# A change to a kernel

A Trainium2 kernel in Tile. Each change is traced through the code before it is run; then its result is given, and at the end why.

## The inputs

From the reference program:

~~~python
D_MODEL = 1024
BATCH = 1
SEQ = 256
DEPTH = 1
CHUNK = 64
N_META = 16
Q_BLOCK = 128
HEAD_DIM = 64
N_HEADS_FOX = 8
N_HEADS_SB = 8
WIDTH_FOX = N_HEADS_FOX * HEAD_DIM
WIDTH_SB = N_HEADS_SB * HEAD_DIM
D_FF = 2816
CONV_WIDTH = 3
EPS = 1e-6
SPLIT_SIZES = (WIDTH_FOX, WIDTH_FOX, WIDTH_FOX, N_HEADS_FOX,
               WIDTH_SB, WIDTH_SB, WIDTH_SB, D_MODEL, D_MODEL)
PROJ_WIDTH = sum(SPLIT_SIZES)
SPLIT_POINTS = tuple(sum(SPLIT_SIZES[:i + 1]) for i in range(len(SPLIT_SIZES) - 1))
PLE_DIM = 256
N_DIFF_HEADS = 8
DIFF_HEAD_DIM = 64
DIFF_V_DIM = 2 * DIFF_HEAD_DIM
N_RET_HEADS = 4
RET_KEY_DIM = 128
RET_VAL_DIM = 2 * RET_KEY_DIM
D_FF_2 = 4 * D_MODEL
RET_CHUNK = 128
DIFF_QK_W = N_DIFF_HEADS * 2 * DIFF_HEAD_DIM
DIFF_V_W = N_DIFF_HEADS * DIFF_V_DIM
RET_QK_W = N_RET_HEADS * RET_KEY_DIM
RET_V_W = N_RET_HEADS * RET_VAL_DIM
D_IN = sum(IN_SPLITS)
_drawn_inputs = setup_inputs
def setup_inputs(seed=0):
    out = dict(first_inputs(seed))
    for name, value in second_inputs(seed + 1).items():
        if name != "x":
            out[name + "_2"] = value
    return out
def setup_inputs(seed=0):
    import zlib
    import numpy as np
    out = dict(_drawn_inputs(seed))
    spreads = {}
    factors = {'conv_b': 3.039,
     'g_mix_2': 5.298,
     'lam_q1_2': 200.0,
     'lam_k1_2': 5.993,
     'lam_q2_2': 40.84,
     'lam_k2_2': 23.877,
     'g_diff_sub_2': 190.3,
     'g_ret_sub_2': 37.996,
     'g_mlp_2': 13.837,
     'g_ple_2': 200.0,
     'w_ple_gate_2': 31.568,
     'p_2': 8.0,
     'w_ple_2': 8.0}
    for name, (base, spread) in spreads.items():
        noise = np.random.default_rng([zlib.crc32(name.encode()), seed]).standard_normal(out[name].shape)
        drawn = base * np.exp(spread * noise) if base else spread * noise
        out[name] = __import__('jax').numpy.asarray(drawn.astype(out[name].dtype))
    for name, factor in factors.items():
        out[name] = (out[name] * factor).astype(out[name].dtype)
    return out
~~~

## The kernel

This version passes the check below. Parts that the changes do not touch are left out, as marked.

~~~python
from contextlib import ExitStack
import numpy as np
import concourse.bass as bass
import concourse.bass_isa as bass_isa
import concourse.tile as tile
from concourse import mybir
from concourse._compat import with_exitstack
F32 = mybir.dt.float32
F32R = mybir.dt.float32r
BF16 = mybir.dt.bfloat16
AF = mybir.ActivationFunctionType
ALU = mybir.AluOpType
AX = mybir.AxisListType
PSUM = bass.MemoryType.PSUM
P = 128
D = 1024
KD = D // P
L1 = 272
T0 = 14
NQ = L1 - T0
N2 = 256
FF1 = 2816
KF1 = FF1 // P
FF2 = 4096
KF2 = FF2 // P
EPS = 1e-6
NEG = -1.0e30
# ... lines 28 to 35 stand in the diff
def f32(ap):
    return ap.bitcast(F32)
class Weights:
    def __init__(self, nc, raw, hi, lo, plan):
        self.nc, self.rawp, self.hip, self.lop = nc, raw, hi, lo
        self.plan = plan
        self.raw, self.parts = {}, {}
        self.loaded = 0
        self.units = 0
        self.todo = []
        self.at = 0
    def load(self, upto):
        while self.loaded < min(upto, 2 * len(self.plan)):
            i, half = divmod(self.loaded, 2)
            src, nk, ncol = self.plan[i]
            k0, k1 = (nk // 2, nk) if half else (0, nk // 2)
            t = self.rawp.tile([P, SLAB // 2], F32, tag="raw", name="raw")
            v = t[:, :(k1 - k0) * ncol].rearrange("p (k c) -> p k c", k=k1 - k0)
            self.nc.sync.dma_start(v, src[k0 * P:k1 * P, :].rearrange("(k p) c -> p k c", p=P))
            self.raw[self.loaded] = t
            self.loaded += 1
    def split_unit(self):
        i, half = divmod(self.units, 2)
        if i >= len(self.plan):
            return
        _, nk, ncol = self.plan[i]
# ... lines 62 to 64 left out
        hi, lo = self.parts[i]
# ... lines 66 to 72 left out
    def finish(self):
        for lo, w, hi in self.todo:
            self.nc.vector.tensor_tensor(lo, w, f32(hi), ALU.subtract)
        self.todo = []
# ... lines 77 to 83 stand in the diff
        self.finish()
    def next(self):
        i = self.at
        while self.units < 2 * (i + 1):
            self.split_unit()
            self.finish()
        self.at = i + 1
        _, nk, ncol = self.plan[i]
        hi, lo = self.parts.pop(i)
        return (hi[:, :nk * ncol].rearrange("p (k c) -> p k c", k=nk),
# ... lines 94 to 108 stand in the diff
        for g in gens:
            try:
                next(g)
                keep.append(g)
            except StopIteration:
                pass
        return keep
    def evac(self):
# ... lines 117 to 134 stand in the diff
    def drain(self):
        while self.queue or self.active:
            self.tick()
@with_exitstack
# ... lines 139 to 142 left out
):
    nc = tc.nc
    ctx.enter_context(tc.manual_schedule())
    cp = ctx.enter_context(tc.tile_pool(name="const", bufs=1))
    up = ctx.enter_context(tc.tile_pool(name="act", bufs=1))
    rawp = ctx.enter_context(tc.tile_pool(name="rawp", bufs=RAW))
    hip = ctx.enter_context(tc.tile_pool(name="hip", bufs=3))
    lop = ctx.enter_context(tc.tile_pool(name="lop", bufs=3))
    tp = ctx.enter_context(tc.tile_pool(name="tmp", bufs=2))
    sp = ctx.enter_context(tc.tile_pool(name="small", bufs=2))
    mmp = ctx.enter_context(tc.tile_pool(name="mm", bufs=4, space=PSUM))
    atp = ctx.enter_context(tc.tile_pool(name="at", bufs=4, space=PSUM))
    V, A, T, G = nc.vector, nc.scalar, nc.tensor, nc.gpsimd
    w_in, w_in_2 = w_in[0], w_in_2[0]
    plan = []
    def cols(w, c0, n, k0=0, nk=KD):
        plan.append((w[k0 * P:(k0 + nk) * P, c0:c0 + n], nk, n))
    def all_cols(w, c0, width, step=256, nk=KD):
        for c in range(c0, c0 + width, step):
# ... lines 162 to 169 stand in the diff
    all_cols(w_in, 3080, 2048)
    all_cols(w_o_fox[0], 0, D, 512, 4)
    all_cols(w_o_sb[0], 0, D, 512, 4)
    all_cols(w_out[0], 0, D)
    all_cols(w_ple[0], 0, D, 1024, 2)
    for i in range(FF1 // 256):
        cols(w_up[0], i * 256, 256)
        cols(w_up[0], FF1 + i * 256, 256)
# ... lines 178 to 184 stand in the diff
    all_cols(w_ff1[0], 0, FF2)
    for c in range(0, D, 256):
        for k in range(0, KF2, 8):
            cols(w_ff2[0], c, 256, k)
    all_cols(w_ple_gate[0], 0, D)
    ws = Weights(nc, rawp, hip, lop, plan)
    side = Side()
    def unit(tag, dtype=F32, shape=(P, KD, N2)):
        return up.tile(list(shape), dtype, tag=tag, name=tag)
    tab = cp.tile([P, 256], F32, name="tab")
    ident, ntri = tab[:, 0:128], tab[:, 128:256]
# ... lines 196 to 212 stand in the diff
        G.dma_start(grow[r0:r0 + n, 1, :], ap.rearrange("(k p) -> k p", p=P))
    for a in range(2):
        G.dma_start(grow[44 * a:44 * a + 44, 2, :], conv_w[0, a].rearrange("(k p) -> k p", p=P))
    G.dma_start(grow[0:44, 3, :], conv_w[0, 2].rearrange("(k p) -> k p", p=P))
# ... lines 217 to 220 left out
    G.dma_start(dist, table[:, 1092:1476])
    bf = cp.tile([8, 1], F32, name="bf")
    G.dma_start(bf, b_forget.rearrange("a h -> h a"))
    lamv = cp.tile([1, 4, 64], F32, name="lamv")
# ... lines 225 to 239 stand in the diff
    u7 = unit("u7", shape=(P, 2048))
    vext2 = u7[0:16, 0:1024].rearrange("p (h c) -> p h c", h=8)
    vb = u7[:, 1024:2048].rearrange("p (k c) -> p k c", k=2)
    vb2 = misc[0:16, 512:1024]
# ... lines 244 to 247 left out
    def at():
        return bank(atp, "at")
    def mm():
        return bank(mmp, "mm")
    def mul(o, a, b):
        V.tensor_tensor(o, a, b, ALU.mult)
    def add(o, a, b):
        V.tensor_tensor(o, a, b, ALU.add)
    def stt(o, a, s, b, op0=ALU.mult, op1=ALU.mult):
        V.scalar_tensor_tensor(out=o, in0=a, scalar=s, in1=b, op0=op0, op1=op1)
    def split(hi, lo, src):
        A.activation(hi, src, AF.Copy)
        V.tensor_tensor(lo, src, f32(hi), ALU.subtract)
    def split_gain(hi, lo, src, g):
        A.activation(hi, src, AF.Identity, scale=g)
        stt(lo, src, g, f32(hi), ALU.mult, ALU.subtract)
    def mm3(ps, sh, sl, mh, ml, first, last):
        T.matmul(ps, sh, mh, start=first, stop=False)
        T.matmul(ps, sh, ml, start=False, stop=False)
        T.matmul(ps, sl, mh, start=False, stop=last)
    def feat_tile(ps, W, c, m, X, k, kx, s0, n, first, last):
        mm3(ps[:m, :n], W[0][:, k, c:c + m], W[1][:, k, c:c + m],
            X[0](kx)[:, s0:s0 + n], X[1](kx)[:, s0:s0 + n], first, last)
    def chunks(hi, lo):
        return (lambda k: hi[:, k, :]), (lambda k: lo[:, k, :])
    def rstd_narrow(ss, rows, c, invn, cap=False):
# ... lines 274 to 278 left out
            keep = sp.tile([P, 16], F32, tag="nk", name="nk")[:rows, :c]
# ... lines 280 to 289 left out
        A.activation(y0, y0, AF.Exp, scale=-0.5)
        stt(t, y0, -0.5, y0)
        mul(t, t, v)
        stt(y, t, 1.5, y0, ALU.add, ALU.mult)
# ... lines 294 to 302 stand in the diff
                     start=True, stop=True)
    def tp_tile(tag, n):
        if tag == "acc":
            return tp.tile([P, NQ], F32, tag="acc", name="acc", bufs=2)[:, :n]
        if n <= L1:
            return tp.tile([P, L1], F32, tag="s", name=tag, bufs=8)[:, :n]
        return tp.tile([P, 418], F32, tag="b", name=tag, bufs=7)[:, :n]
    def period(gen=None):
        ws.start()
        side.evac()
        if gen is not None:
# ... lines 314 to 345 stand in the diff
                W = ws.next()
                nk = min(8, kall - k0)
                for t in range(2):
                    for k in range(nk):
                        feat_tile(pss[t], W, t * P, P, X, k, k0 + k, 0, n,
                                  k0 + k == 0, k0 + k == kall - 1)
                    period(evac(pss[t], 2 * g + t) if k0 + nk == kall else None)
    R = cp.tile([P, KD, NQ], F32, name="R")
# ... lines 354 to 370 stand in the diff
        junk = unit("u3", shape=(P, D))
        A.activation(junk, htok[:, 0, :], AF.Square, accum_out=ss0[:, 0:1])
        A.activation(junk, htok[:, 1, :], AF.Square, accum_out=ss0[:, 1:2])
        A.activation(junk[0:16], htok2[0:16, :], AF.Square, accum_out=ss0[0:16, 2:3])
        y = rstd_narrow(ss0, P, 3, 1.0 / D)
        yield
        ps = at()
        bcast(ps, y, TOK1)
        A.activation(rb, ps[:, :L1], AF.Copy)
        A.activation(rb8, ps[:, T0:L1], AF.Copy, scale=0.125)
# ... lines 381 to 383 left out
        ps = at()
# ... lines 385 to 388 left out
        V.tensor_scalar(out=gc[:, 40:41], in0=gc[:, 40:41], scalar1=1.0 - LAM_INIT, scalar2=None,
                        op0=ALU.mult)
        yield
    G_MIX, G_DIFF, G_RET, G_MLP, G_PLE, G_FIN = 32, 40, 41, 49, 57, 65
    CW, CB = (73, 117, 161), 205
    def g1(i):
        return gc[:, i:i + 1]
    u4 = unit("u4", shape=(P, KD, L1))
    u5 = unit("u5", shape=(P, KD, L1))
    qa, ka = u4[:, 0:4, 0:NQ], u4[:, 4:8, :]
    qb, kb = u5[:, 0:4, 0:NQ], u5[:, 4:8, :]
    rbq = rb[:, T0:L1]
    Oh = Ol = None
# ... lines 402 to 419 left out
    def ev_f(ps):
# ... lines 421 to 423 left out
        V.tensor_scalar(out=nx, in0=nx, scalar1=-1.0, scalar2=bf, op0=ALU.mult, op1=ALU.subtract)
        A.activation(t, nx, AF.Abs)
        A.activation(t, t, AF.Exp, scale=-1.0)
        A.activation(t, t, AF.Ln, bias=1.0)
        yield
        stt(nx, nx, 0.0, t, ALU.max, ALU.add)
        V.tensor_tensor_scan(out=t, data0=nx, data1=nx, initial=0.0, op0=ALU.add, op1=ALU.bypass)
# ... lines 431 to 436 left out
        V.tensor_copy(ccol[0:16, 2, :], pt[0:16, 16:24])
    def ev_k(k):
        def go(ps, c):
# ... lines 440 to 450 stand in the diff
        T.matmul(S[:, 0:418], identb, maskb[:, m, :], start=True, stop=False, skip_group_check=True)
        k, q = k[r:r + 64, c, :], q[r:r + 64, c, :]
        T.matmul(S[:, 0:258], k[:, 0:128], q, start=False, stop=False, skip_group_check=True)
        T.matmul(S[:, 258:402], k[:, 128:256], q[:, 114:258], start=False, stop=False,
                 skip_group_check=True)
        T.matmul(S[0:16, 402:418], k[:, 256:272], q[:, 242:258], start=False, stop=True,
                 skip_group_check=True)
    pair = {}
    def fox(h):
# ... lines 460 to 464 left out
        V.tensor_scalar(out=m, in0=S[:, 0:258], scalar1=ccol[:, 0, h:h + 1], scalar2=None, op0=ALU.add)
# ... lines 466 to 470 left out
        yield
        e = tp_tile("e", 418)
        stt(e[:, 0:258], S[:, 0:258], ccol[:, 0, h:h + 1], mx, ALU.add, ALU.subtract)
# ... lines 474 to 480 stand in the diff
        T.matmul(ps[:, 114:258], vext[:, 1, h, :], e[:, 258:402], start=False, stop=False,
                 skip_group_check=True)
        T.matmul(ps[:, 242:258], vext2[:, h, :], e[0:16, 402:418], start=False, stop=True,
                 skip_group_check=True)
# ... lines 485 to 496 left out
    def sbk(h):
        c, r = h // 2, 64 * (h % 2)
        S = at()
        scores(S, 1, kb, qb, c, r)
        yield
        a = tp_tile("e", 418)
# ... lines 503 to 511 stand in the diff
                     skip_group_check=True)
# ... lines 513 to 519 stand in the diff
        hs = slice(h * 64, h * 64 + 64)
        T.matmul(ps[r:r + 64, 0:258], vb[:, 0, hs], e[:, 0:258], start=True, stop=False,
                 skip_group_check=True)
        T.matmul(ps[r:r + 64, 114:258], vb[:, 1, hs], e[:, 258:402], start=False, stop=False,
                 skip_group_check=True)
        T.matmul(ps[r:r + 64, 242:258], vb2[:, hs], e[0:16, 402:418], start=False, stop=True,
                 skip_group_check=True)
        if r:
# ... lines 528 to 570 stand in the diff
    xh = unit("xh", F32R, (P, KD, L1))
    xl = unit("xl", F32R, (P, KD, L1))
    X1 = chunks(xh, xl)
    def ev_mix(ps, j):
        t = tp_tile("t", NQ)
        mul(t, ps[:, :NQ], gb[:, j, :])
        add(t, t, ga[:, j, :])
# ... lines 578 to 602 stand in the diff
            ps = at()
            for t in range(2):
# ... lines 605 to 663 stand in the diff
    conv = {}
    def ev_conv(ps, j):
        g, i = divmod(j, 2)
# ... lines 667 to 679 left out
            return
        yield
        mul(t, t, conv.pop(f))
# ... lines 683 to 696 stand in the diff
    rbk = up.tile([P, N2], F32, tag="rbC", name="rbk")
    nlam = cp.tile([P, 1], F32, name="nlam")
    q2 = unit("u0")
    k2 = unit("u1")
    va = unit("u2", shape=(P, 2, D))
    u3 = unit("u3")
    qr, kr = u3[:, 0:4, :], u3[:, 4:8, :]
    vr = unit("u4", shape=(P, 2, D))
    yr = unit("u7")
    ya = None
    def lam_task():
# ... lines 708 to 710 left out
        V.tensor_reduce(out=s[:, 0:2], in_=t, axis=AX.X, op=ALU.add)
        A.activation(s[:, 0:2], s[:, 0:2], AF.Exp)
        V.tensor_tensor(s[:, 2:3], s[:, 1:2], s[:, 0:1], ALU.subtract)
        V.tensor_scalar(out=s[:, 3:4], in0=s[:, 2:3], scalar1=-LAM_INIT, scalar2=None, op0=ALU.add)
        yield
# ... lines 716 to 740 stand in the diff
        al = tp_tile("al", 384)
        A.activation(al, dist, AF.Copy, scale=float(2.0 ** -(h + 1)))
        S = [at(), at()]
# ... lines 744 to 760 left out
        V.reciprocal(rs, st[:, 4:8])
        V.tensor_scalar(out=rs[:, 2:4], in0=rs[:, 2:4], scalar1=nlam, scalar2=None, op0=ALU.mult)
        for t, (a, b) in enumerate(((0, 128), (128, 384))):
# ... lines 764 to 807 stand in the diff
        S = at()
        T.matmul(S[:, 0:256], kr[:, h, 0:128], qr[:, h, :], start=True, stop=True)
        T.matmul(S[:, 256:384], kr[:, h, 128:256], qr[:, h, 128:256], start=True, stop=True)
# ... lines 811 to 814 left out
        ps = at()
        for e in range(2):
            vs = slice(h * 256 + e * P, h * 256 + (e + 1) * P)
            o = e * 256
            T.matmul(ps[:, o:o + 256], vr[:, 0, vs], s[:, 0:256], start=True, stop=False,
                     skip_group_check=True)
            T.matmul(ps[:, o + 128:o + 256], vr[:, 1, vs], s[:, 256:384], start=False, stop=True,
                     skip_group_check=True)
        yield
        A.activation(yr[:, 2 * h:2 * h + 2, :].rearrange("p a c -> p (a c)"), ps, AF.Copy)
# ... lines 825 to 925 stand in the diff
        A.activation(t, ps[:, :N2], AF.Relu)
        hi, lo = gh[j // 8][:, j % 8, :], gl[j // 8][:, j % 8, :]
        mul(t, t, t)
# ... lines 929 to 951 stand in the diff
    def ev_ple_gate(ps, j):
        t = tp_tile("t", NQ)[:, :N2]
        r = Rx[:, j, :]
        mul(t, ps[:, :N2], rb5)
        A.activation(t, t, AF.Sigmoid)
        yield
# ... lines 958 to 977 stand in the diff
                        op0=ALU.mult)
        nc.sync.dma_start(out[0, i * P:(i + 1) * P, :], yo[:, i, :])
def _table():
# ... lines 981 to 1000 left out
def kernel(**inputs):
# ... lines 1002 to 1008 left out
    for name in _INS:
        a = np.ascontiguousarray(inputs[name])
        arrays[f"in_{name}_dram"] = a
        args.append(nc.dram_tensor(f"in_{name}_dram", a.shape, _mybir.dt.from_np(a.dtype), kind="ExternalInput").ap())
    for i, (shape, dtype) in enumerate(_OUTS):
        dt = _mybir.dt.from_np(np.dtype(dtype))
        args.append(nc.dram_tensor(f"out_{i}_dram", shape, dt, kind="ExternalOutput").ap())
# ... lines 1016 to 1019 left out
~~~

## The check

Each version is built for the chip and then run in the instruction-level simulator with its race detector on. The run must end, and the outputs must be finite and agree with the reference within bounds. A version can fail by a data race, a semaphore race, a deadlock, NaN or inf, wrong values, a read of memory that it has not written, or a refusal by the build. The simulator fills memory that was never written with NaN and refuses most reads of bytes that still belong to an earlier tile. Tile gives a tile its slot at its first write; tiles of one tag take their slots in the order in which the code first writes them, while other ready work may be reordered; a deadlock over slots is found when the kernel is built.

## Change 1, to the kernel above

~~~diff
--- before.py
+++ after.py
@@ -28,8 +28,10 @@
 BIG = 2.0 ** 120
 LAM_INIT = 0.2
 SLAB = 8 * 264
+EXP_LN = "natural_log_exp_and_others"
 AHEAD = 2
 RAW = 5
+WARM = 10
 TOK1 = ((0, 128), (128, 128), (256, 16))
 TOKQ = ((0, 86), (86, 86), (172, 86))
 TOK2 = ((0, 128), (128, 128))
@@ -77,7 +79,7 @@
         self.load(self.units + RAW)
     def start(self, n=None):
         lead = self.units - 2 * self.at
-        for _ in range(min(2 * AHEAD - lead, n or (2 if lead < 2 * AHEAD - 1 else 1))):
+        for _ in range(min(2 * AHEAD - lead, n or (2 if lead < 2 else 1))):
             self.split_unit()
     def pump(self, n=None):
         self.start(n)
@@ -94,15 +96,12 @@
                 lo[:, :nk * ncol].rearrange("p (k c) -> p k c", k=nk))
 class Side:
     def __init__(self):
-        self.evacs = []
-        self.first = []
-        self.active = []
-        self.queue = []
-        self.gap = 0
+        self.evacs, self.first = [], []
+        self.active, self.queue = [], []
         self.clock = 0
-        self.last = -99
-    def add(self, gen):
-        self.queue.append(gen)
+        self.due = 0
+    def add(self, gen, gap=2.0):
+        self.queue.append((gen, gap))
     @staticmethod
     def step(gens):
         keep = []
@@ -117,18 +116,16 @@
         self.first = self.step(self.first)
         keep = []
         for stage, g in sorted(self.evacs, key=lambda e: e[0]):
-            try:
-                next(g)
+            if self.step([g]):
                 keep.append((stage + 1, g))
-            except StopIteration:
-                pass
         self.evacs = keep
-    def tick(self, width=4, gap=2):
+    def tick(self):
         self.clock += 1
         self.active = self.step(self.active)
-        if self.queue and len(self.active) < width and self.clock - self.last >= gap:
-            self.last = self.clock
-            self.active += self.step([self.queue.pop(0)])
+        if self.queue and self.clock >= self.due:
+            g, gap = self.queue.pop(0)
+            self.due = max(self.due + gap, self.clock + gap - 0.75)
+            self.active += self.step([g])
     def flush(self):
         while self.evacs:
             self.evac()
@@ -162,8 +159,8 @@
             cols(w, c, step, 0, nk)
     cols(w_in, 1024, 256)
     cols(w_in, 1280, 264)
-    all_cols(w_in, 512, 512)
-    all_cols(w_in, 0, 512)
+    for c in (512, 0, 768, 256):
+        cols(w_in, c, 256)
     all_cols(w_in, 2056, 512)
     all_cols(w_in, 1544, 512)
     all_cols(w_in, 2568, 512)
@@ -178,7 +175,13 @@
     for c in range(0, D, 256):
         for k in range(0, KF1, 8):
             cols(w_down[0], c, 256, k, min(8, KF1 - k))
-    all_cols(w_in_2, 0, 8192)
+    cols(w_in_2, 0, 256)
+    cols(w_in_2, D, 256)
+    all_cols(w_in_2, 2 * D, D)
+    for c in range(256, D, 256):
+        cols(w_in_2, c, 256)
+        cols(w_in_2, D + c, 256)
+    all_cols(w_in_2, 3 * D, 5 * D)
     all_cols(w_br_diff[0], 0, D)
     all_cols(w_br_ret[0], 0, D)
     all_cols(w_out_2[0], 0, D)
@@ -196,17 +199,20 @@
     misc = unit("ple", shape=(P, 2048))
     grow = misc[:, 0:512].rearrange("p (a c) -> p a c", a=4)
     gc = cp.tile([P, 256], F32, name="gc")
-    nc.sync.dma_start(tab, table[:, 0:256])
-    nc.sync.dma_start(grow[0:32, 0, :], norm_gains[0].rearrange("a (k p) -> (a k) p", p=P))
-    ws.load(2)
     htok = unit("u0", shape=(P, 2, D))
     htok2 = unit("u1", shape=(P, D))
     x0 = x[0]
+    half = D // 2
     A.dma_start(htok[0:16, 0, :], meta)
-    A.dma_start(htok[16:128, 0, :], x0[0:112, :])
-    A.dma_start(htok[:, 1, :], x0[112:240, :])
+    nc.sync.dma_start(htok[16:128, 0, :half], x0[0:112, :half])
+    A.dma_start(htok[:, 1, :half], x0[112:240, :half])
+    nc.sync.dma_start(tab, table[:, 0:256])
     A.dma_start(htok2[0:16, :], x0[240:256, :])
+    nc.sync.dma_start(htok[16:128, 0, half:], x0[0:112, half:])
+    A.dma_start(htok[:, 1, half:], x0[112:240, half:])
+    nc.sync.dma_start(grow[0:32, 0, :], norm_gains[0].rearrange("a (k p) -> (a k) p", p=P))
     ws.load(RAW)
+    A.preload_act_table_set(EXP_LN)
     for r0, ap in ((0, g_mix[0]), (8, g_diff[0]), (9, g_ret[0].rearrange("h (a p) -> (h a p)", p=P)),
                    (17, g_mlp[0]), (25, g_ple[0]), (33, g_final)):
         n = ap.shape[0] // P
@@ -225,15 +231,9 @@
     for i, ap in enumerate((lam_q1, lam_q2, lam_k1, lam_k2)):
         G.dma_start(lamv[:, i, :], ap)
     ones = cp.tile([P, P], F32, name="ones")
-    V.memset(ones, 1.0)
     nones = cp.tile([P, P], F32, name="nones")
-    V.memset(nones, -1.0)
-    epsb = cp.tile([P, 1], F32, name="epsb")
-    V.memset(epsb, EPS)
     ss0 = cp.tile([P, 3], F32, name="ss0")
-    V.memset(ss0, 1.0)
     ccol = cp.tile([P, 3, 8], F32, name="ccol")
-    V.memset(ccol, 0.0)
     identb = cp.tile([P, P], BF16, name="identb")
     maskb = cp.tile([P, 2, 418], BF16, name="maskb")
     vext = unit("u6", shape=(P, 2, 8, P))
@@ -294,9 +294,20 @@
         if cap:
             mul(y, y, keep)
         return y
-    def col_sums(ps, sq, toks, first=True, last=True):
-        for i, (t0, n) in enumerate(toks):
-            T.matmul(ps[:n, i:i + 1], sq[:, t0:t0 + n], ones[:, 0:1], start=first, stop=last)
+    class Sums:
+        def __init__(self, toks, count=KD):
+            self.toks, self.left, self.ps = toks, count, None
+        def add(self, sq):
+            first = self.ps is None
+            if first:
+                self.ps = at()
+            self.left -= 1
+            for i, (t0, n) in enumerate(self.toks):
+                T.matmul(self.ps[:n, i:i + 1], sq[:, t0:t0 + n], ones[:, 0:1],
+                         start=first and i == 0, stop=self.left == 0, skip_group_check=True)
+        def rstd(self, invn=1.0 / D):
+            rows = max(n for _, n in self.toks)
+            return rstd_narrow(self.ps[:rows, :len(self.toks)], rows, len(self.toks), invn)
     def bcast(ps, y, toks):
         for i, (t0, n) in enumerate(toks):
             T.matmul(ps[:, t0:t0 + n], y[0:n, i:i + 1].to_broadcast([n, P]), ident[0:n, 0:n],
@@ -314,32 +325,55 @@
             side.evacs.append((0, gen))
         side.tick()
         ws.finish()
-    def tiles_of(n):
-        for _ in range(n):
+    def feat_tiles(slabs, X, s0, n):
+        for _ in range(slabs):
             W = ws.next()
             for c in range(0, W[0].shape[2] - W[0].shape[2] % P, P):
-                yield W, c
-    def linear(slabs, X, s0, n, nk, evac, wave=0, stats=None):
-        it = enumerate(tiles_of(slabs))
+                yield lambda ps, k, nk, W=W, c=c: feat_tile(
+                    ps, W, c, P, X, k, k, s0, n, k == 0, k == nk - 1)
+    def token_tiles(slabs, X):
+        for _ in range(slabs):
+            W = ws.next()
+            for t in range(2):
+                yield lambda ps, k, nk, W=W, ts=slice(t * P, (t + 1) * P): mm3(
+                    ps[:, 0:256], X[0](k)[:, ts], X[1](k)[:, ts], W[0][:, k, :], W[1][:, k, :],
+                    k == 0, k == nk - 1)
+    def linear(tiles, nk, evac, wave=0, make=None, sums=None, after=None, settle=9):
+        j = 0
         if wave:
-            side.flush()
-            got = [next(it) for _ in range(wave)]
+            for _ in range(settle):
+                if side.evacs:
+                    side.evac()
+            got = [next(tiles) for _ in range(wave)]
             pss = [mm() for _ in got]
-            for k in range(nk):
-                for ps, (j, (W, c)) in zip(pss, got):
-                    feat_tile(ps, W, c, P, X, k, k, s0, n, k == 0, k == nk - 1)
-            if stats is not None:
-                side.first = side.step([stats])
-            for ps, (j, _) in zip(pss, got):
+            sqs = []
+            for k in range(nk + 1):
+                if make is not None:
+                    sqs.append(make(k))
+                if k:
+                    for ps, f in zip(pss, got):
+                        f(ps, k - 1, nk)
+                    if sums is not None and k > 1:
+                        sums.add(sqs[k - 2])
+                if k == nk - 2:
+                    side.flush()
+            if sums is not None:
+                sums.add(sqs[nk - 1])
+            if after is not None:
+                side.first = side.step([after])
+            for ps in pss:
                 side.evacs.append((0, evac(ps, j)))
                 side.tick()
                 ws.pump()
-        for j, (W, c) in it:
+                j += 1
+        for f in tiles:
             ps = mm()
             for k in range(nk):
-                feat_tile(ps, W, c, P, X, k, k, s0, n, k == 0, k == nk - 1)
+                f(ps, k, nk)
             period(evac(ps, j))
+            j += 1
     def deep(groups, kall, X, n, evac):
+        side.flush()
         for g in range(groups):
             pss = [mm(), mm()]
             for k0 in range(0, kall, 8):
@@ -354,17 +388,39 @@
     xh = unit("xh", F32R, (P, KD, L1))
     xl = unit("xl", F32R, (P, KD, L1))
     X1 = chunks(xh, xl)
-    ps = at()
-    T.transpose(ps[:, 0:32], grow[0:32, 0, :], ident[0:32, 0:32])
-    A.activation(gc[:, 0:32], ps[:, 0:32], AF.Copy)
-    for k in range(KD):
+    zb = cp.tile([P, 512], BF16, name="zb")
+    V.memset(zb, 0.0)
+    ps = mm()
+    for _ in range(WARM):
+        T.matmul(ps, zb[:, 0:P], zb, start=True, stop=True)
+    V.memset(ones, 1.0)
+    V.memset(nones, -1.0)
+    V.memset(ss0, 1.0)
+    V.memset(ccol, 0.0)
+    gps = at()
+    T.transpose(gps[:, 0:32], grow[0:32, 0, :], ident[0:32, 0:32])
+    A.activation(gc[:, 0:32], gps[:, 0:32], AF.Copy)
+    def head_transpose(k):
         ps = at()
         ks = slice(k * P, (k + 1) * P)
         T.transpose(ps[:, 0:128], htok[:, 0, ks], ident)
         T.transpose(ps[:, 128:256], htok[:, 1, ks], ident)
         T.transpose(ps[:, 256:272], htok2[0:16, ks], ident[0:16, 0:16])
-        split_gain(xh[:, k, :], xl[:, k, :], ps[:, 0:L1], gc[:, k:k + 1])
-        A.activation(R[:, k, :], ps[:, T0:L1], AF.Copy)
+        return ps
+    heads = {}
+    def head_make(k):
+        if k == 0:
+            for i in range(3):
+                heads[i] = head_transpose(i)
+        if k + 3 < KD:
+            heads[k + 3] = head_transpose(k + 3)
+        if k < KD:
+            ps = heads.pop(k)
+            split_gain(xh[:, k, :], xl[:, k, :], ps[:, 0:L1], gc[:, k:k + 1])
+            A.activation(R[:, k, :], ps[:, T0:L1], AF.Copy)
+            if k in (0, 3, 5, 7):
+                ws.split_unit()
+                ws.finish()
     rb = up.tile([P, L1], F32, tag="rbA", name="rb")
     rb8 = up.tile([P, NQ], F32, tag="rbB", name="rb8")
     def first_stats():
@@ -440,11 +496,11 @@
             mul(k[:, c, :], ps[:, :L1], rb)
             yield
         return go
-    def ev_q(q, task):
+    def ev_q(q, task, gap):
         def go(ps, c):
             mul(q[:, c, :], ps[:, :NQ], rb8)
-            side.add(task(2 * c))
-            side.add(task(2 * c + 1))
+            side.add(task(2 * c), gap)
+            side.add(task(2 * c + 1), gap)
             yield
         return go
     def scores(S, m, k, q, c, r):
@@ -474,7 +530,6 @@
         stt(e[:, 258:402], S[:, 258:402], ccol[:, 1, h:h + 1], mx[:, 114:258], ALU.add, ALU.subtract)
         stt(e[:, 402:418], S[:, 402:418], ccol[:, 2, h:h + 1], mx[:, 242:258], ALU.add, ALU.subtract)
         A.activation(e, e, AF.Exp)
-        yield
         ps = at()
         T.matmul(ps[:, 0:258], vext[:, 0, h, :], e[:, 0:258], start=True, stop=False,
                  skip_group_check=True)
@@ -503,9 +558,7 @@
         A.activation(a, S[:, 0:418], AF.Abs)
         A.activation(a, a, AF.Exp, scale=-1.0)
         A.activation(a, a, AF.Ln, bias=1.0)
-        yield
         stt(a, S[:, 0:418], 0.0, a, ALU.max, ALU.add)
-        yield
         for o0, o1, l, i0 in ((0, 258, ntri, 0), (258, 402, ntri, 258), (402, 418, ntri, 402),
                               (114, 258, nones, 258), (242, 258, nones, 402), (386, 402, nones, 402)):
             T.matmul(S[:, o0:o1], l, a[:, i0:i0 + o1 - o0], start=False, stop=True,
@@ -513,7 +566,6 @@
         yield
         e = tp_tile("p", 418)
         A.activation(e, S[:, 0:418], AF.Exp)
-        yield
         if r == 0:
             pair["s"] = at()
         ps = pair["s"]
@@ -528,43 +580,56 @@
             yield
             split(Oh[:, 4 + c, :], Ol[:, 4 + c, :], ps[:, 0:258])
     def va_phase():
-        j = 0
+        W = None
         for i in range(2):
-            W = ws.next()
-            for c in range(0, 256, P):
-                ps = mm()
-                for k in range(KD):
-                    feat_tile(ps, W, c, P, X1, k, k, 0, L1, k == 0, k == KD - 1)
-                if j == 0:
-                    side.first = side.step([first_stats()])
-                    side.evacs.append((0, ev_v(ps, j, True)))
-                    side.add(set_up())
-                    ws.pump()
-                else:
-                    period(ev_v(ps, j, True))
-                j += 1
+            units = ws.units
+            W = W2 = None
+            if i == 0:
+                pss = [mm(), mm()]
+                for k in range(KD + 1):
+                    head_make(k)
+                    if k == 0:
+                        W = ws.next()
+                    if k:
+                        for c in range(2):
+                            feat_tile(pss[c], W, c * P, P, X1, k - 1, k - 1, 0, L1, k == 1, k == KD)
+                side.first = side.step([first_stats()])
+                side.add(set_up())
+                for c in range(2):
+                    side.evacs.append((0, ev_v(pss[c], c, True)))
+            else:
+                W = ws.next()
+                for c in range(2):
+                    ps = mm()
+                    for k in range(KD):
+                        feat_tile(ps, W, c * P, P, X1, k, k, 0, L1, k == 0, k == KD - 1)
+                    period(ev_v(ps, 2 + c, True))
         ps = mm()
         for k in range(KD):
             feat_tile(ps, W, 256, 8, X1, k, k, 0, L1, k == 0, k == KD - 1)
         period(ev_f(ps))
+    def at_offset(evac, j0):
+        return lambda ps, j: evac(ps, j + j0)
     va_phase()
-    linear(2, X1, 0, L1, KD, ev_k(ka))
     Oh = unit("u2", F32R, (P, KD, NQ))
     Ol = unit("u3", F32R, (P, KD, NQ))
-    linear(2, X1, T0, NQ, KD, ev_q(qa, fox))
-    linear(2, X1, 0, L1, KD, ev_k(kb))
-    linear(2, X1, T0, NQ, KD, ev_q(qb, sbk))
-    linear(2, X1, 0, L1, KD, lambda ps, c: ev_v(ps, c, False))
+    for i in (0, 2):
+        linear(feat_tiles(1, X1, 0, L1), KD, at_offset(ev_k(ka), i))
+        linear(feat_tiles(1, X1, T0, NQ), KD, at_offset(ev_q(qa, fox, 2.0), i))
+    linear(feat_tiles(2, X1, 0, L1), KD, ev_k(kb))
+    linear(feat_tiles(2, X1, T0, NQ), KD, ev_q(qb, sbk, 1.5))
+    linear(feat_tiles(2, X1, 0, L1), KD, lambda ps, c: ev_v(ps, c, False))
     ga = unit("u0", shape=(P, KD, NQ))
     gb = unit("u1", shape=(P, KD, NQ))
     def ev_gate(ps, j):
         mul((ga if j < 8 else gb)[:, j % 8, :], ps[:, :NQ], rbq)
         yield
-    linear(8, X1, T0, NQ, KD, ev_gate)
+    linear(feat_tiles(8, X1, T0, NQ), KD, ev_gate)
     side.flush()
     side.drain()
     A.activation(ga, ga, AF.Sigmoid)
     A.activation(gb, gb, AF.Sigmoid)
+    A.preload_act_table_set(EXP_LN)
     def ev_fox(ps, j):
         mul(ga[:, j, :], ps[:, :NQ], ga[:, j, :])
         yield
@@ -578,25 +643,21 @@
         A.activation(xh[:, j, 0:NQ], t, AF.Copy)
         yield
         V.tensor_tensor(xl[:, j, 0:NQ], t, f32(xh[:, j, 0:NQ]), ALU.subtract)
-    linear(2, chunks(Oh, Ol), 0, NQ, 4, ev_fox)
-    linear(2, (lambda k: Oh[:, 4 + k, :], lambda k: Ol[:, 4 + k, :]), 0, NQ, 4, ev_mix)
+    OB = (lambda k: Oh[:, 4 + k, :]), (lambda k: Ol[:, 4 + k, :])
+    linear(feat_tiles(2, chunks(Oh, Ol), 0, NQ), 4, ev_fox)
+    linear(feat_tiles(2, OB, 0, NQ), 4, ev_mix)
     ptok = unit("u4", shape=(P, 2, 256))
     G.dma_start(ptok, p_2[0, 0].rearrange("(t p) c -> p t c", p=P))
     ph = unit("u5", F32R, (P, 2, N2))
     pl = unit("u6", F32R, (P, 2, N2))
     raw = unit("u7", shape=(P, KD, NQ))
-    accs = {}
-    def ev_raw(n, key):
+    def ev_raw(n, sums):
         def go(ps, j):
+            sq = tp_tile("sq", n)
+            A.activation(sq, ps[:, :n], AF.Square)
             A.activation(raw[:, j, 0:n], ps[:, :n], AF.Copy)
-            if j == 0:
-                accs[key] = tp_tile("acc", NQ)
-                A.activation(accs[key][:, :n], ps[:, :n], AF.Square)
-            else:
-                sq = tp_tile("sq", NQ)
-                A.activation(sq[:, :n], ps[:, :n], AF.Square)
-                add(accs[key][:, :n], accs[key][:, :n], sq[:, :n])
-            yield
+            yield
+            sums.add(sq)
         return go
     def p_prep():
         for k in range(2):
@@ -605,59 +666,66 @@
                 T.transpose(ps[:, t * P:(t + 1) * P], ptok[:, t, k * P:(k + 1) * P], ident)
             yield
             split(ph[:, k, :], pl[:, k, :], ps[:, 0:N2])
-    side.flush()
     side.add(p_prep())
-    linear(4, X1, 0, NQ, KD, ev_raw(NQ, "m"), wave=3)
-    side.flush()
-    def narrow(acc, toks, invn=1.0 / D):
-        ps = at()
-        col_sums(ps, acc, toks)
-        rows = max(n for _, n in toks)
-        return rstd_narrow(ps[:rows, :len(toks)], rows, len(toks), invn)
+    sm = Sums(TOKQ)
+    linear(feat_tiles(4, X1, 0, NQ), KD, ev_raw(NQ, sm), wave=3)
+    side.drain()
     ple = unit("ple")
-    def ev_ple(ps, j):
-        A.activation(ple[:, j, :], ps[:, :N2], AF.Copy)
-        yield
-    def residual(acc, toks, off, n, gout, gnext, key):
+    def residual(sums, toks, off, n, gout, gnext, fill=None):
         ws.pump(4)
-        y = narrow(acc, toks)
-        side.drain()
-        if key == "h1":
-            linear(1, chunks(ph, pl), 0, N2, 2, ev_ple)
+        side.evac()
+        if fill is not None:
+            fill(1)
+        side.flush()
+        y = sums.rstd()
+        if fill is not None:
+            fill(3)
         pb = at()
         bcast(pb, y, toks)
+        if fill is not None:
+            fill(4)
         hi = unit("xh", F32R, (P, KD, L1))
         lo = unit("xl", F32R, (P, KD, L1))
-        acc = accs[key] = tp_tile("acc", n)
         late = []
-        for k in range(KD + 1):
+        def make(k):
+            sq = None
             if k < KD:
                 t = tp_tile("t", n)
                 r = R[:, k, off:off + n]
                 stt(t, raw[:, k, 0:n], g1(gout + k), pb[:, :n])
                 add(r, r, t)
                 A.activation(hi[:, k, 0:n], r, AF.Identity, scale=g1(gnext + k))
-                sq = tp_tile("sq", n) if k else acc
+                sq = tp_tile("sq", n)
                 A.activation(sq, r, AF.Square)
-            for f in late:
-                f()
-            late = []
+            if late:
+                late.pop()()
             if k < KD:
-                late.append(lambda k=k, r=r: stt(lo[:, k, 0:n], r, g1(gnext + k), f32(hi[:, k, 0:n]),
-                                                 ALU.mult, ALU.subtract))
-                if k:
-                    late.append(lambda sq=sq: add(acc, acc, sq))
-        return chunks(hi, lo)
-    def next_rstd(key, toks, n, dst, box):
-        y = narrow(accs[key][:, :n], toks)
-        box["y"] = y
+                late.append(lambda: stt(lo[:, k, 0:n], r, g1(gnext + k), f32(hi[:, k, 0:n]),
+                                        ALU.mult, ALU.subtract))
+            return sq
+        return chunks(hi, lo), make
+    def next_rstd(sums, n, dst, box):
+        y = box["y"] = sums.rstd()
         yield
         ps = at()
-        bcast(ps, y, toks)
+        bcast(ps, y, sums.toks)
         for d, s in dst:
             A.activation(d, ps[:, :n], AF.Copy, scale=s)
+    def ple_filler():
+        W = ws.next()
+        X = chunks(ph, pl)
+        done = []
+        def fill(n):
+            for _ in range(n):
+                j = len(done)
+                done.append(j)
+                ps = mm()
+                for k in range(2):
+                    feat_tile(ps, W, j * P, P, X, k, k, 0, N2, k == 0, k == 1)
+                A.activation(ple[:, j, :], ps[:, :N2], AF.Copy)
+        return fill
     box = {}
-    X2 = residual(accs["m"], TOKQ, 0, NQ, 8, 16, "h1")
+    X2, make = residual(sm, TOKQ, 0, NQ, 8, 16, ple_filler())
     fh = [unit(f"u{i}", F32R) for i in range(3)]
     fl = [unit(f"u{i + 3}", F32R) for i in range(3)]
     rb2 = up.tile([P, NQ], F32, tag="rbC", name="rb2")
@@ -683,14 +751,15 @@
         A.activation(fh[f // 8][:, f % 8, :], t, AF.Copy)
         yield
         V.tensor_tensor(fl[f // 8][:, f % 8, :], t, f32(fh[f // 8][:, f % 8, :]), ALU.subtract)
-    linear(KF1, X2, 0, NQ, KD, ev_conv, wave=3,
-           stats=next_rstd("h1", TOKQ, NQ, [(rb2, 1.0)], box))
-    side.flush()
+    s1 = Sums(TOKQ)
+    linear(feat_tiles(KF1, X2, 0, NQ), KD, ev_conv, wave=3, make=make, sums=s1,
+           after=next_rstd(s1, NQ, [(rb2, 1.0)], box))
     raw = unit("u7", shape=(P, KD, NQ))
+    sf = Sums(TOK2)
     deep(4, KF1, (lambda k: fh[k // 8][:, k % 8, :], lambda k: fl[k // 8][:, k % 8, :]), N2,
-         ev_raw(N2, "f"))
-    side.flush()
-    X3 = residual(accs["f"], TOK2, 2, N2, 24, G_MIX, "x1")
+         ev_raw(N2, sf))
+    A.preload_act_table_set(EXP_LN)
+    X3, make = residual(sf, TOK2, 2, N2, 24, G_MIX)
     Rx = R[:, :, 2:258]
     rb3 = up.tile([P, N2], F32, tag="rbA", name="rb3")
     rbn = up.tile([P, N2], F32, tag="rbB", name="rbn")
@@ -716,25 +785,20 @@
         ps = at()
         T.matmul(ps[:, 0:1], ones[0:1, :], s[0:1, 3:4], start=True, stop=True)
         V.tensor_copy(nlam, ps[:, 0:1])
-    def ev_to(dst, scale, task=None, every=1):
+    def ev_to(dst, scale, j0=0, task=None):
         def go(ps, j):
-            mul(dst[:, j, :], ps[:, :N2], scale)
+            mul(dst[:, j0 + j, :], ps[:, :N2], scale)
             if task is not None:
-                side.add(task(j))
+                side.add(task(j0 + j), 3.0)
             yield
         return go
-    def tokens(slabs, X, dst, col):
-        def ev(ps, c, t):
-            A.activation(dst[:, t, c:c + 256], ps[:, 0:256], AF.Identity, scale=col[:, t:t + 1])
-            yield
-        for i in range(slabs):
-            W = ws.next()
-            for t in range(2):
-                ps = mm()
-                for k in range(KD):
-                    a, b = X[0](k)[:, t * P:(t + 1) * P], X[1](k)[:, t * P:(t + 1) * P]
-                    mm3(ps[:, 0:256], a, b, W[0][:, k, :], W[1][:, k, :], k == 0, k == KD - 1)
-                period(ev(ps, i * 256, t))
+    def ev_tokens(dst):
+        def go(ps, j):
+            c, t = divmod(j, 2)
+            A.activation(dst[:, t, c * 256:(c + 1) * 256], ps[:, 0:256], AF.Identity,
+                         scale=r3[:, t:t + 1])
+            yield
+        return go
     ssd = cp.tile([P, 16], F32, name="ssd")
     ssr = cp.tile([P, 8], F32, name="ssr")
     def diff(h):
@@ -764,44 +828,60 @@
             V.tensor_scalar(out=nl[1][:, a:b], in0=nl[1][:, a:b], scalar1=rs[:, 2 + t:3 + t],
                             scalar2=None, op0=ALU.mult)
             stt(nl[0][:, a:b], nl[0][:, a:b], rs[:, t:t + 1], nl[1][:, a:b], ALU.mult, ALU.add)
-        yield
         pt = at()
         for i in range(3):
             T.transpose(pt[:, i * P:(i + 1) * P], nl[0][:, i * P:(i + 1) * P], ident)
+        yield
         aT = tp_tile("aT", 384)
         A.activation(aT, pt[:, 0:384], AF.Copy)
-        yield
         ps = at()
         hs = slice(h * P, (h + 1) * P)
         T.matmul(ps[:, 0:256], va[:, 0, hs], aT[:, 0:256], start=True, stop=False,
                  skip_group_check=True)
         T.matmul(ps[:, 128:256], va[:, 1, hs], aT[:, 256:384], start=False, stop=True,
                  skip_group_check=True)
+        yield
         A.activation(ya[:, h, :], ps[:, 0:256], AF.Copy)
-        sq = tp_tile("sq", NQ)[:, :N2]
+        sq = tp_tile("sq", N2)
         V.tensor_scalar(out=sq, in0=ps[:, 0:256], scalar1=-2.0 ** 64, scalar2=2.0 ** 64, op0=ALU.max,
                         op1=ALU.min)
         A.activation(sq, sq, AF.Square, scale=2.0 ** -4)
-        yield
-        ps = at()
-        col_sums(ps, sq, TOK2)
-        V.tensor_copy(ssd[:, 2 * h:2 * h + 2], ps[:, 0:2])
+        s = Sums(TOK2, 1)
+        s.add(sq)
+        yield
+        V.tensor_copy(ssd[:, 2 * h:2 * h + 2], s.ps[:, 0:2])
     def diff_norm():
-        yield
-        yield
-        yield
-        yield
-        yield
-        yield
         y = rstd_narrow(ssd, P, 16, 2.0, cap=True)
         yield
         for h in range(8):
             ps = at()
             bcast(ps, y[:, 2 * h:2 * h + 2], TOK2)
-            t = tp_tile("t", NQ)[:, :N2]
+            yield
+            t = tp_tile("t", N2)
             stt(t, ya[:, h, :], g1(G_DIFF), ps[:, 0:N2])
             split(yah[:, h, :], yal[:, h, :], t)
-            yield
+    def ret_norm():
+        for _ in range(3):
+            yield
+        y = rstd_narrow(ssr, P, 8, 1.0 / 256)
+        yield
+        for k in range(KD):
+            t = tp_tile("t", N2)
+            A.activation(t, gr[:, k, :], AF.Sigmoid)
+            mul(gr[:, k, :], gr[:, k, :], t)
+            if k % 2:
+                yield
+        A.activation(gate_a, gate_a, AF.Sigmoid)
+        for h in range(4):
+            ps = at()
+            bcast(ps, y[:, 2 * h:2 * h + 2], TOK2)
+            yield
+            for e in range(2):
+                k = 2 * h + e
+                t = tp_tile("t", N2)
+                stt(t, yr[:, k, :], g1(G_RET + k), ps[:, 0:N2])
+                mul(t, t, gr[:, k, :])
+                split(yrh[:, k, :], yrl[:, k, :], t)
     def ret(h):
         dec = tp_tile("dec", 384)
         G.dma_start(dec, table[:, 1476 + 384 * h:1860 + 384 * h])
@@ -825,101 +905,87 @@
         sq = [tp_tile("sq", N2), tp_tile("sq", N2)]
         A.activation(sq[0], ps[:, 0:256], AF.Square)
         A.activation(sq[1], ps[:, 256:512], AF.Square)
-        yield
-        ps = at()
-        for t, (t0, n) in enumerate(TOK2):
-            for e in range(2):
-                T.matmul(ps[:, t:t + 1], sq[e][:, t0:t0 + n], ones[:, 0:1],
-                         start=e == 0, stop=e == 1)
-        V.tensor_copy(ssr[:, 2 * h:2 * h + 2], ps[:, 0:2])
-    box = {}
+        s = Sums(TOK2, 2)
+        s.add(sq[0])
+        s.add(sq[1])
+        yield
+        V.tensor_copy(ssr[:, 2 * h:2 * h + 2], s.ps[:, 0:2])
     side.add(lam_task())
-    linear(4, X3, 0, N2, KD, ev_to(q2, rbn), wave=3,
-           stats=next_rstd("x1", TOK2, N2, [(rb3, 1.0), (rbn, -0.125),
-                                                     (rbk, 128.0 ** -0.5)], box))
-    linear(4, X3, 0, N2, KD, ev_to(k2, rb3))
+    sx = Sums(TOK2)
+    def ev_qk(ps, j):
+        return ev_to(q2 if j < 2 else k2, rbn if j < 2 else rb3)(ps, j % 2)
+    linear(feat_tiles(2, X3, 0, N2), KD, ev_qk, wave=3, make=make, sums=sx,
+           after=next_rstd(sx, N2, [(rb3, 1.0), (rbn, -0.125), (rbk, 128.0 ** -0.5)], box))
     r3 = cp.tile([P, 2], F32, name="r3")
     V.tensor_copy(r3, box["y"])
-    tokens(4, X3, va, r3)
+    linear(token_tiles(4, X3), KD, ev_tokens(va))
     side.flush()
     ya = unit("u5")
-    for h in range(8):
-        side.add(diff(h))
-    linear(2, X3, 0, N2, KD, ev_to(qr, rb3))
-    linear(2, X3, 0, N2, KD, ev_to(kr, rbk))
-    tokens(4, X3, vr, r3)
+    side.add(diff(0), 3.0)
+    side.add(diff(1), 3.0)
+    for j in (2, 4, 6):
+        linear(feat_tiles(1, X3, 0, N2), KD, ev_to(q2, rbn, j))
+        linear(feat_tiles(1, X3, 0, N2), KD, ev_to(k2, rb3, j, diff))
+    linear(feat_tiles(2, X3, 0, N2), KD, ev_to(qr, rb3))
+    linear(feat_tiles(2, X3, 0, N2), KD, ev_to(kr, rbk))
+    linear(token_tiles(4, X3), KD, ev_tokens(vr))
     side.flush()
     for h in range(4):
         side.add(ret(h))
-    while any(g.gi_code.co_name == "diff" for g in side.queue + side.active):
-        side.tick()
     gr = unit("u6")
+    linear(feat_tiles(4, X3, 0, N2), KD, ev_to(gr, rb3))
     yah = unit("u0", F32R)
     yal = unit("u1", F32R)
-    side.add(diff_norm())
-    linear(4, X3, 0, N2, KD, ev_to(gr, rb3))
     gate_a = unit("u2")
-    gate_r = unit("u4")
-    linear(4, X3, 0, N2, KD, ev_to(gate_a, rb3))
-    linear(4, X3, 0, N2, KD, ev_to(gate_r, rb3))
+    side.add(diff_norm(), 1.0)
+    yrh = unit("u3", F32R)
+    linear(feat_tiles(4, X3, 0, N2), KD, ev_to(gate_a, rb3))
     side.flush()
     side.drain()
-    ry = rstd_narrow(ssr, P, 8, 1.0 / 256)
-    A.activation(gate_a, gate_a, AF.Sigmoid)
-    sg = unit("u3")
-    A.activation(sg, gr, AF.Sigmoid)
-    A.activation(gate_r, gate_r, AF.Sigmoid)
-    mul(gr, gr, sg)
-    yrh = unit("xh", F32R, (P, KD, L1))
-    yrl = unit("xl", F32R, (P, KD, L1))
-    def ret_norm():
-        for h in range(4):
-            ps = at()
-            bcast(ps, ry[:, 2 * h:2 * h + 2], TOK2)
-            for e in range(2):
-                k = 2 * h + e
-                t = tp_tile("t", NQ)[:, :N2]
-                stt(t, yr[:, k, :], g1(G_RET + k), ps[:, 0:N2])
-                mul(t, t, gr[:, k, :])
-                split(yrh[:, k, 0:N2], yrl[:, k, 0:N2], t)
-            yield
+    yrl = unit("u5", F32R)
+    side.add(ret_norm(), 1.0)
+    gate_r = unit("u4")
+    linear(feat_tiles(4, X3, 0, N2), KD, ev_to(gate_r, rb3))
+    side.flush()
     def ev_brd(ps, j):
         mul(gate_a[:, j, :], ps[:, :N2], gate_a[:, j, :])
         yield
-    side.add(ret_norm())
-    linear(4, chunks(yah, yal), 0, N2, KD, ev_brd)
+    linear(feat_tiles(4, chunks(yah, yal), 0, N2), KD, ev_brd)
     side.drain()
-    mh = unit("u5", F32R)
-    ml = unit("u7", F32R)
+    A.activation(gate_r, gate_r, AF.Sigmoid)
+    A.preload_act_table_set(EXP_LN)
+    mh = unit("xh", F32R, (P, KD, L1))
+    ml = unit("xl", F32R, (P, KD, L1))
     def ev_brr(ps, j):
         t = tp_tile("t", NQ)[:, :N2]
         mul(t, ps[:, :N2], gate_r[:, j, :])
         add(t, t, gate_a[:, j, :])
-        A.activation(mh[:, j, :], t, AF.Copy)
-        yield
-        V.tensor_tensor(ml[:, j, :], t, f32(mh[:, j, :]), ALU.subtract)
-    linear(4, chunks(yrh, yrl), 0, N2, KD, ev_brr)
+        A.activation(mh[:, j, 0:N2], t, AF.Copy)
+        yield
+        V.tensor_tensor(ml[:, j, 0:N2], t, f32(mh[:, j, 0:N2]), ALU.subtract)
+    linear(feat_tiles(4, chunks(yrh, yrl), 0, N2), KD, ev_brr)
     side.flush()
-    xh = unit("xh", F32R, (P, KD, L1))
-    xl = unit("xl", F32R, (P, KD, L1))
-    def square_sum(src, j, key):
-        if j == 0:
-            accs[key] = tp_tile("acc", NQ)
-            A.activation(accs[key][:, :N2], src, AF.Square)
-        else:
-            sq = tp_tile("sq", NQ)[:, :N2]
-            A.activation(sq, src, AF.Square)
-            add(accs[key][:, :N2], accs[key][:, :N2], sq)
-    def ev_x2(ps, j):
-        r = Rx[:, j, :]
-        add(r, ps[:, :N2], r)
-        split_gain(xh[:, j, 0:N2], xl[:, j, 0:N2], r, g1(G_MLP + j))
-        yield
-        square_sum(r, j, "x2")
-    linear(4, chunks(mh, ml), 0, N2, KD, ev_x2, wave=3)
-    side.flush()
-    gh = [unit(f"u{i}", F32R) for i in range(4)]
-    gl = [unit(f"u{i + 4}", F32R) for i in range(4)]
+    xh = unit("u3", F32R)
+    xl = unit("u5", F32R)
+    def ev_x(hi, lo, scale, gain, sums):
+        def go(ps, j):
+            r = Rx[:, j, :]
+            if scale is None:
+                add(r, ps[:, :N2], r)
+            else:
+                t = tp_tile("t", N2)
+                mul(t, ps[:, :N2], scale)
+                add(r, r, t)
+            split_gain(hi[:, j, :], lo[:, j, :], r, g1(gain + j))
+            sq = tp_tile("sq", N2)
+            A.activation(sq, r, AF.Square)
+            yield
+            sums.add(sq)
+        return go
+    s2 = Sums(TOK2)
+    linear(feat_tiles(4, chunks(mh, ml), 0, N2), KD, ev_x(xh, xl, None, G_MLP, s2), wave=3)
+    gh = [unit(f"u{i}", F32R) for i in (0, 1, 2, 4)]
+    gl = [unit(f"u{i}", F32R) for i in (6, 7)]
     rbs = up.tile([P, N2], F32, tag="rbA", name="rbs")
     def ev_ff1(ps, j):
         t = tp_tile("t", NQ)[:, :N2]
@@ -929,23 +995,20 @@
         A.activation(hi, t, AF.Copy)
         yield
         V.tensor_tensor(lo, t, f32(hi), ALU.subtract)
-    box = {}
-    linear(16, chunks(xh, xl), 0, N2, KD, ev_ff1, wave=3,
-           stats=next_rstd("x2", TOK2, N2, [(rbs, 1.0)], box))
+    side.evac()
+    gl += [unit(t, F32R, (P, KD, L1))[:, :, 0:N2] for t in ("xh", "xl")]
+    linear(feat_tiles(16, chunks(xh, xl), 0, N2), KD, ev_ff1, wave=3, settle=0)
     side.flush()
-    mul(rbs, rbs, rbs)
-    xh2 = unit("xh", F32R, (P, KD, L1))
-    xl2 = unit("xl", F32R, (P, KD, L1))
-    def ev_x3(ps, j):
-        t = tp_tile("t", NQ)[:, :N2]
-        r = Rx[:, j, :]
-        mul(t, ps[:, :N2], rbs)
-        add(r, r, t)
-        split_gain(xh2[:, j, 0:N2], xl2[:, j, 0:N2], r, g1(G_PLE + j))
-        yield
-        square_sum(r, j, "x3")
-    deep(4, KF2, (lambda k: gh[k // 8][:, k % 8, :], lambda k: gl[k // 8][:, k % 8, :]), N2, ev_x3)
-    side.flush()
+    def square_rb():
+        yield from next_rstd(s2, N2, [(rbs, 1.0)], box)
+        mul(rbs, rbs, rbs)
+    side.add(square_rb())
+    xh2 = unit("u3", F32R)
+    xl2 = unit("u5", F32R)
+    s3 = Sums(TOK2)
+    deep(4, KF2, (lambda k: gh[k // 8][:, k % 8, :], lambda k: gl[k // 8][:, k % 8, :]), N2,
+         ev_x(xh2, xl2, rbs, G_PLE, s3))
+    side.evac()
     rb5 = up.tile([P, N2], F32, tag="rbB", name="rb5")
     yo = unit("u0", shape=(P, 2, D))
     ob = []
@@ -958,20 +1021,22 @@
         mul(t, t, ple[:, j, :])
         add(r, r, t)
         A.activation(t, r, AF.Identity, scale=g1(G_FIN + j))
-        square_sum(r, j, "x4")
-        yield
+        sq = tp_tile("sq", N2)
+        A.activation(sq, r, AF.Square)
+        if j == 7:
+            A.preload_act_table_set(EXP_LN)
+        yield
+        s4.add(sq)
         if j % 4 == 0:
             ob.extend([at(), at()])
         for i in range(2):
             o = ob[2 * (j // 4) + i]
             T.transpose(o[:, (j % 4) * P:(j % 4 + 1) * P], t[:, i * P:(i + 1) * P], ident)
-    box = {}
-    linear(4, chunks(xh2, xl2), 0, N2, KD, ev_ple_gate, wave=3,
-           stats=next_rstd("x3", TOK2, N2, [(rb5, 1.0)], box))
+    s4 = Sums(TOK2)
+    linear(feat_tiles(4, chunks(xh2, xl2), 0, N2), KD, ev_ple_gate, wave=3, settle=0,
+           after=next_rstd(s3, N2, [(rb5, 1.0)], box))
     side.flush()
-    ps = mm()
-    col_sums(ps, accs["x4"][:, :N2], TOK2)
-    y = rstd_narrow(ps[:, 0:2], P, 2, 1.0 / D)
+    y = s4.rstd()
     for i in range(2):
         A.activation(yo[:, i, 0:512], ob[i], AF.Identity, scale=y[:, i:i + 1])
         V.tensor_scalar(out=yo[:, i, 512:1024], in0=ob[2 + i], scalar1=y[:, i:i + 1], scalar2=None,
~~~

### Trace

1. The diff in order, effects only.
- Constants `EXP_LN`, `WARM`; `start` without `n` takes 2 units only if `lead < 2` (tags raw, whi, wlo).
- `Side`: queue holds `(gen, gap)`, with `due` replacing width and `last`.
- The `plan` order changes: fox k/q slabs alternate, as do the second block's q/k slabs.
- Head DMAs are split by `half`; a table preload is added; `epsb` is removed and the memsets move.
- `Sums` replaces `col_sums` and `acc`: one `at` bank held from the first add to `rstd`.
- `feat_tiles`, `token_tiles`, `linear` with `make`, `sums`, `after`, `settle`; `deep` flushes first.
- Warm matmuls on `zb`; `head_transpose`, `head_make` (tag at, xh, xl, R).
- `ev_q` gap; yields dropped in `fox` and `sbk`; `va_phase` rewritten.
- `ev_raw`, `residual`, `next_rstd`, `ple_filler`.
- `ev_to`, `ev_tokens`, `diff`, `diff_norm`, `ret_norm`, `ret`; units u0 to u7, xh, xl reassigned.
- `ev_x`, `square_rb`; the final gate adds `s4`, and the end reads `s4.rstd()` where `ps = mm()` stood.

2. Plan against consumption. Fox: `(512, 0, 768, 256)` gives k0, q0, k1, q1; the loop `for i in (0, 2)` runs k then q with `at_offset` 0 and 2. Agreement. Second block: slabs q0, k0, then 2D..3D, then three q/k pairs. Consumers: `ev_qk` sends j<2 to q2 and j 2,3 to k2 columns 0,1; tokens take 4 slabs; then j0 = 2, 4, 6. The orders match.

3. Head. Does the `at` pool of 4 jam? `gps` is written and copied to `gc`. `head_make(0)` writes banks 0, 1, 2, then `heads[3]`, which takes the fourth or gps's slot; gps's reader is already issued. At k=1, `heads[4]` needs head 0's slot, read by `split_gain` and the R copy in trip 0. At k=5..7 nothing new is transposed. Each need is met by an earlier reader. In the mm pool, warm `ps` plus two `pss` is three of four. `zb` is set by `V.memset(zb, 0.0)` before the warm matmuls.

4. Weights in the head. Units: k=0 makes 1, `ws.next()` makes 2, k=3, 5, 7 make 3, 4, 5. Unit 5 is slab 2's first half; slabs 0, 1, 2 occupy hip's three buffers. The next allocation is slab 3, after slab 0's matmuls are issued. Closed.

5. `Sums` flags. Are columns cleared by a later start? `start=first and i == 0` starts once. For TOKQ every write covers 86 rows, quadrants 0 to 2; for TOK2 128 rows. The PSUM page of the Trainium skill states that a `first_mm` matmul clears the bank's bits over the quadrants written and that later matmuls overwrite where the bit is clear. Thus columns 1 and 2 overwrite on the first add, then accumulate. The numbers hold.

6. `make` in a wave. Trip k makes `t` and `sq` (tag s, 8 bufs); `sums.add(sqs[k-2])` trails by two trips. About four to six tiles are live. The last `late` runs in trip 8, `make(8)`, before the k-1=7 matmuls read lo. Written before read.

7. Reassigned units at the end. ff1 reads xh (u3), xl (u5). With `settle=0`, is tile 7 written? The last `period` appends ev 7; the single `side.evac()` steps it through `split_gain` and its Square. The `k == 6` flush then does `s2.add`. So xh[7] precedes its read at k-1=7. gh uses u0, u1, u2, u4 and gl u6, u7, xh, xl, whose former readers (of yah, yal, gate_a, gate_r, gr, yr, mh, ml) are already issued. The same argument covers xh2 before the ple gate.

8. `square_rb`: queued before `deep`. The first `ev_x` step comes after eight periods of group 0; the generator starts at a first due tick and ends one tick later, so rbs is squared by then. s2 holds one `at` bank through ff1, and nothing else there takes that tag.

9. Final gate. Count the `at` banks. The pool is `tc.tile_pool(name="at", bufs=4, space=PSUM)`, and `at()` is `bank(atp, "at")`. Per tile:
`s4.add(sq)`
`if j % 4 == 0: ob.extend([at(), at()])`
then transposes into `o = ob[2 * (j // 4) + i]`.
j=0: `Sums.add` finds `self.ps is None`, takes an `at()` and writes it: live 1. Then ob[0], ob[1] are written: live 3. j=1..3 use the same ones. j=4: ob[2] is written: live 4. ob[3] is then written by the i=1 transpose and needs a fifth slot.

10. Can any of the four be freed before that transpose? ob[0] and ob[1] are read only in the closing loop, `A.activation(yo[:, i, 0:512], ob[i], ... scale=y[:, i:i + 1])`, which needs `y`. ob[2] is read there too. `s4.ps` is read by `y = s4.rstd()`, after `side.flush()`, and needs the adds of j=5, 6, 7, which follow ob[3]'s first transpose on TensorE. Even past that queue order, tags are first written in code order and all releases come after the closing reads. `y` depends on s4's last add; freeing s4.ps would need tiles 5 to 7's adds ahead of ob[3]'s write, yet under `tc.manual_schedule()` they are traced behind it.

11. Was this the case before? The removed lines read `ps = mm()` and `col_sums(ps, accs["x4"][:, :N2], TOK2)`: the running sum lived in SBUF and its bank came from the mm pool, so `at` held exactly the four ob banks. `s3.ps` and its broadcast bank do not alter the count; `next_rstd` reads them and they go free.

12. Other places. `epsb` may have been used in the left-out `rstd_narrow` lines; this cannot be told. `diff` and `ret` each hold short-lived banks whose reads follow within a step or two; their middle lines are left out.

13. Weighing: five `at` tiles must be live in four slots, on every schedule in traced order. The slot wait of ob[3]'s first write depends on work behind it. The forecast is a slot deadlock, found while the kernel is built, before values matter.

Verdict before the run: it deadlocks (chance of passing: 4 in 100).

### Result

The version deadlocked.

~~~text
DeadlockException: Deadlock detected!
Tile at_11170 (needed by I-11172, InstMatmult from kernel.py::1034) is waiting for a slot of tag 'at' (without tag= or offset=, a tile's tag is its name) of pool 'at' (bufs=4); all of that tag's slots are held by at_11082, at_11085, at_11086, at_11169.
If the tiles on a line above must be live at the same time, raise bufs= for their tag or give some of them another tag.
  line 1081, in kernel: with _tile.TileContext(nc) as tc:
~~~

## Trying a fix

Steps 9 and 10 found this fault. In the message, at_11082 is likely `s4.ps`, at_11085 and at_11086 `ob[0]` and `ob[1]`, at_11169 `ob[2]`; at_11170, wanted by I-11172, is `ob[3]`. A repair must give one of the five banks another pool; `mm` has room.

~~~diff
--- before.py
+++ after.py
@@ -1029,5 +1029,5 @@
         s4.add(sq)
         if j % 4 == 0:
-            ob.extend([at(), at()])
+            ob.extend([at(), mm() if j else at()])
         for i in range(2):
             o = ob[2 * (j // 4) + i]
~~~

`at` then holds exactly `s4.ps` and `ob[0]` to `ob[2]`, once the broadcast bank for `rb5` is read. `ob[3]` is first written in the third step of tile 4, in the period after tile 7's matmuls. There `mm` needs slots for `ob[3]` and tile 7 only, tile 6 being read earlier in that period. The remaining risk is a wrong value or read order elsewhere in this large change, which the build failure hid. Chance of passing: 82 in 100.

The patched version passed the check.

The run confirms that with `ob[3]` in `mm` the kernel builds and agrees with the reference; it was not run on a chip. The patch cures the fault for the check and keeps the whole change. It gives up one `mm` slot from `ob[3]`'s first write to the closing loop. "A repair must give one of the five banks another pool" is too strong: copying an output bank to SBUF would also free a slot.

## Why change 1 failed

The deciding rule is the slot count, taken from the code and the message: a tile keeps its slot until its last reader, and `bufs=4` allows four such tiles of tag `at`. Before the change the sum lived in SBUF as `acc`, and its bank came from `ps = mm()`, so `at` held just the four `ob` banks.

On a chip. The build stops while the instructions are being ordered, so no program exists and nothing reaches a chip.

The trace in hindsight. The forecast was right, and by the reported cause: steps 9 to 11 decided it. Step 8 is false where it says that the first `ev_x` step comes after eight periods of group 0: the seventh period appends the first evac and the eighth period's `side.evac()` steps it, so seven periods come before it. Its conclusion stands, since `square_rb` needs only two ticks. Step 10 is loose where it says that all releases come after the closing reads: `s4.ps` is last read by `s4.rstd()`, before them, but that too is traced behind `ob[3]`'s transpose. Step 12 left `epsb` and the middle of `diff` and `ret` open on left-out lines; the patched version keeps all of them and passes, which settles them for this check.

To carry over. When an accumulator moves from SBUF into a PSUM tile held from its first add to its last read, count every tile of that pool tag live over the whole span, including output banks whose only readers need the accumulated result.
